# A change to a kernel

A Trainium2 kernel in raw Bass. Each change is traced through the code before it is run; then its result is given, and at the end why.

## The inputs

From the reference program:

~~~python
D_MODEL = 1024
BATCH = 1
SEQ = 1024
DEPTH = 1
HEAD_DIM = 64
N_SB_HEADS = 6
DIL_GROUPS = ((128, 1), (512, 4), (2048, 16))
HG = 2
N_DIL_HEADS = HG * len(DIL_GROUPS)
N_X_HEADS = 4
N_MEM = 256
D_FF = 2816
N_BUCKETS = 32
MAX_DISTANCE = 2048
Q_BLOCK = 128
EPS = 1e-6
N_BRANCH = 3
SB_W = N_SB_HEADS * HEAD_DIM
DIL_W = N_DIL_HEADS * HEAD_DIM
DIL_OUT_W = HG * HEAD_DIM
X_W = N_X_HEADS * HEAD_DIM
IN_COLS = 3 * SB_W + 3 * DIL_W + X_W + N_BRANCH * D_MODEL
kernel_name = "hybrid_gated_stickbreak_dilated_memory_macaron"
_drawn_inputs = setup_inputs
def setup_inputs(seed: int = 0) -> dict:
    key = jax.random.key(seed)
    ks = jax.random.split(key, 24)
    f32 = jnp.float32
    def w(k, shape, fan_in, mult=1.0):
        return jax.random.normal(k, shape, f32) * (mult * fan_in ** -0.5)
    def gain(k, shape):
        return 1.0 + 0.05 * jax.random.normal(k, shape, f32)
    return {
        "x": jax.random.normal(ks[0], (BATCH, SEQ, D_MODEL), f32),
        "mem": jax.random.normal(ks[1], (BATCH, N_MEM, D_MODEL), f32),
        "rel_bias": 0.2 * jax.random.normal(ks[2], (N_BUCKETS, N_DIL_HEADS), f32),
        "ffn1_norm": gain(ks[3], (DEPTH, D_MODEL)),
        "ffn1_w_gu": w(ks[4], (DEPTH, D_MODEL, 2 * D_FF), D_MODEL),
        "ffn1_w_down": w(ks[5], (DEPTH, D_FF, D_MODEL), D_FF),
        "mix_norm": gain(ks[6], (DEPTH, D_MODEL)),
        "mem_norm": gain(ks[7], (DEPTH, D_MODEL)),
        "w_in": w(ks[8], (DEPTH, D_MODEL, IN_COLS), D_MODEL),
        "w_mem_kv": w(ks[9], (DEPTH, D_MODEL, 2 * X_W), D_MODEL),
        "dil_q_gain": gain(ks[10], (DEPTH, HEAD_DIM)),
        "dil_k_gain": gain(ks[11], (DEPTH, HEAD_DIM)),
        "x_q_gain": gain(ks[12], (DEPTH, HEAD_DIM)),
        "x_k_gain": gain(ks[13], (DEPTH, HEAD_DIM)),
        "w_br_sb": w(ks[14], (DEPTH, SB_W, D_MODEL), SB_W),
        "w_br_dil": w(ks[15], (DEPTH, DIL_OUT_W, D_MODEL), DIL_OUT_W),
        "w_br_x": w(ks[16], (DEPTH, X_W, D_MODEL), X_W),
        "w_out": w(ks[17], (DEPTH, D_MODEL, D_MODEL), D_MODEL),
        "ffn2_norm": gain(ks[18], (DEPTH, D_MODEL)),
        "ffn2_w_gu": w(ks[19], (DEPTH, D_MODEL, 2 * D_FF), D_MODEL),
        "ffn2_w_down": w(ks[20], (DEPTH, D_FF, D_MODEL), D_FF),
    }
def setup_inputs(seed=0):
    import zlib
    import numpy as np
    out = dict(_drawn_inputs(seed))
    spreads = {}
    factors = {'rel_bias': 26.037,
     'ffn1_norm': 2.728,
     'mem_norm': 8.0,
     'dil_q_gain': 8.0,
     'dil_k_gain': 8.0,
     'x_q_gain': 8.0,
     'x_k_gain': 8.0,
     'ffn2_norm': 3.089}
    for name, (base, spread) in spreads.items():
        noise = np.random.default_rng([zlib.crc32(name.encode()), seed]).standard_normal(out[name].shape)
        drawn = base * np.exp(spread * noise) if base else spread * noise
        out[name] = jnp.asarray(drawn.astype(out[name].dtype))
    for name, factor in factors.items():
        out[name] = (out[name] * factor).astype(out[name].dtype)
    return out
~~~

## The kernel

This version passes the check below. Parts that the changes do not touch are left out, as marked.

~~~python
from contextlib import ExitStack
import numpy as np
import concourse.bass as bass
from concourse import mybir
P = 128
D = 1024
S = 1024
DT = D // P
FF = 2816
FT = FF // P
MEM = 256
MB = MEM // P
# ... lines 13 to 33 left out
BR_OF = ((0, 3), (3, 4), (4, 6))
BR_TURN = (0, 2, 1)
MERGE = [(0, b) for b in range(3)] + [(1, b) for b in range(3)]
MERGE += [(m, 3 + b) for m in range(2) for b in BR_TURN]
MERGE += [(m, b) for m in range(2, DT) for b in (0, 1, 2, 3, 5, 4)]
FILL = 4
HI_AT = (0, 1, 2, 5, 3, 4)
def merge_count(m, b):
    return MERGE.index((m, b)) + 1
def merge_pair(m, b):
    c = MERGE.index((m, b))
    return 2 if c < FILL else c % 4 if c < FILL + 2 else (0, 1, 3, 2)[(c + 2) % 4]
def merge_free(m, b):
    c, pair = MERGE.index((m, b)), merge_pair(m, b)
    return max((i + 1 for i in range(c) if merge_pair(*MERGE[i]) == pair), default=0)
def merge_unit(m, b):
    if b < 3:
        return U_MERGE + 3 * m + b if m < 2 else U_MERGE + 4 * m + b
    return U_MERGE + 6 + m if m < 2 else U_MERGE + 4 * m + 3
DIL = ((128, 1), (512, 4), (2048, 16))
RES, NAT = 3 * P, 2 * P
DN = 32
TOE = 1408
TOE_KINDS = ((2, 0, 8, 256, 0), (1, 0, 8, 256, 256), (1, -4, 8, 256, 512), (1, 4, 8, 256, 768), (0, 128, 1, 384, 1024))
BIAS_AT = ((0, 0, P), (1, P, P), (2, 2 * P, P), (0, 3 * P, P), (3, 4 * P, P), (1, 5 * P, P), (4, 6 * P, 2 * P))
BIAS_W = 8 * P
F32 = mybir.dt.float32
F32R = mybir.dt.float32r
ALU = mybir.AluOpType
ACT = mybir.ActivationFunctionType
AX = mybir.AxisListType
PROJ = [("norm", MEM), ("norm", MEM), ("turn", MEM), ("turn", MEM)]
PROJ += [("copy", S), ("copy", S), ("turn", S)]
PROJ += [("norm", S)] * 6 + [("turn", S)] * 2
PR_SB, PR_DIL = 4, 7
def count_before(kinds, n):
    return sum(k in kinds for k, _ in PROJ[:n])
def kept_before(n):
    return count_before(("norm",), n) - count_before(("norm",), PR_DIL)
def aux_before(n):
    return count_before(("norm", "turn"), n)
def proj_unit(n):
    return U_MEM[n] if n < PR_SB else U_SB + n - PR_SB if n < PR_DIL else U_DIL + 1 + n - PR_DIL
def proj_pair(n):
    return 2 if n < PR_SB else n - PR_SB if n < PR_SB + 2 else 3 if n < PR_DIL else 2 + (n - PR_DIL) % 2
def proj_from(n):
    return 512 * (n % 2) if n < PR_SB else 0
def aux_pair(n):
    return proj_pair(n) if n >= PR_DIL else 3 if n < PR_SB else 2
PAIR_STEPS, SB_STEPS = 12, 36
def sb_step(s):
    p, i = divmod(s, PAIR_STEPS)
    c, j = (1, 7 - i) if i < 8 else (0, 11 - i)
    return p, c, j, max(j * P - 512 * c, 0)
def on_edge(s):
    return sb_step(s)[2] >= 4 * sb_step(s)[1]
def edges_before(s):
    return sum(on_edge(i) for i in range(s))
def chain_first(s):
    return s % PAIR_STEPS in (0, 8)
def chain_last(s):
    return s % PAIR_STEPS in (7, 11)
def chains_before(s):
    return sum(chain_last(i) for i in range(s))
BESIDE = 9
# ... lines 99 to 108 stand in the diff
    return (s - 28) // 2 if s >= 28 and s % 2 == 0 else None
def is_qk(half):
    return half is not None and half < 12 and half // 2 % 3 < 2
def halves_before(half, kind):
    return sum(kind(i) for i in range(half))
def layer(nc, x, mem, weights, gains, head_gains, rel_bias, consts, onehot, out):
    ctx = ExitStack()
    with ctx:
        base = -(-nc.sbuf_base // 64) * 64
        def at(name, off, shape, dt=F32):
            return nc.alloc_sbuf_tensor_at(name, shape, dt, offset=base + off)
        def sem(name):
            return ctx.enter_context(nc.semaphore(name))
        K = 1024
        XT = 0
        HH, HL = 32 * K, 64 * K
        RAW = 96 * K
        WH, WL = RAW + 4 * K * NRAW, RAW + 4 * K * (NRAW + NW)
        MISC = WL + 4 * K * NW
        AR = MISC + 7936
        xT = at("xT", XT, [P, DT, S])
        h_hi = at("h_hi", HH, [P, DT, S], F32R)
        h_lo = at("h_lo", HL, [P, DT, S], F32R)
        raw = at("raw", RAW, [P, NRAW, 1024])
        w_hi = at("w_hi", WH, [P, NW, 8, P], F32R)
        w_lo = at("w_lo", WL, [P, NW, 8, P], F32R)
        cst = at("cst", MISC, [P, 7, P])
        ident, _, _, ones, head_ones, sb_open, sb_shut = (cst[:, i, :] for i in range(7))
        mkT = at("mkT", MISC + 3584, [P, 2, MEM])
        mv = at("mv", MISC + 3584 + 2048, [P, MB, MEM])
        sm = MISC + 3584 + 4096
        g32 = at("g32", sm, [P, 4, DT])
        small = at("small", sm + 128, [P, 22])
        hg, m_ss, m_rs, x_low, x_den, x_rden = (small[:, i:i + w] for i, w in ((0, 4), (4, MB), (6, MB), (8, 4), (12, 4), (16, 4)))
        eps_d, eps_h = (small[:, i:i + 1] for i in range(20, 22))
        x_nat = at("x_nat", HH, [P, DT, 8, P])
        g_raw = at("g_raw", AR, [P, 4, DT])
        hg_raw = at("hg_raw", AR + 128, [P, 4])
        m_nat = at("m_nat", AR + 8 * K, [P, MB, D])
        m_sq = at("m_sq", AR + 44 * K, [P, D])
        mT = at("mT", AR + 24 * K, [P, DT, MEM])
        oh = at("oh", AR + 56 * K, [33, TOE])
        mT_hi = at("mT_hi", AR + 48 * K, [P, DT, MEM], F32R)
        mT_lo = at("mT_lo", AR + 24 * K, [P, DT, MEM], F32R)
        rel = at("rel", sm + 224, [33, 6])
        toe = at("toe", AR + 62 * K, [2, TOE])
        a_hi = at("a_hi", AR, [P, 2 * GT, S], F32R)
        a_lo = at("a_lo", AR + 16 * K, [P, 2 * GT, S], F32R)
        silu = at("silu", AR + 32 * K, [P, 2, S])
        glu = at("glu", AR + 40 * K, [P, 2, S])
        sq = at("sq", AR + 56 * K, [P, 2, S])
        acc = at("acc", AR + 64 * K, [P, S])
        rB = at("rB", AR + 68 * K, [P, S])
        pr_mem = [at(f"pr_mem{i}", AR + (4 + i) * K, [P, MEM]) for i in range(3)]
        pr_x = [at(f"pr_x{i}", AR + (56 + 4 * i) * K, [P, S]) for i in range(3)]
        sq_full, sq_lo = at("sq_full", XT + 28 * K, [P, S]), at("sq_lo", XT + 28 * K, [P, S], F32R)
        sq_hi = at("sq_hi", AR + 12 * K, [P, S], F32R)
        ones_r, head_r = at("ones_r", MISC + 3 * 512, [P, P], F32R), at("head_r", MISC + 4 * 512, [P, P], F32R)
        acc_hi = [None, at("acc_hi1", AR + 48 * K, [P, S], F32R), at("acc_hi2", AR, [P, S], F32R)]
        acc_lo = at("acc_lo", AR + 64 * K, [P, S], F32R)
        xq_sq_hi = at("xq_sq_hi", AR + 36 * K, [P, 2, 512], F32R)
        xq_kept_last = at("xq_kept_last", AR + 38 * K, [P, 512])
        xq_sq, xq_sq_lo = at("xq_sq", AR + 8 * K, [P, 2, 512]), at("xq_sq_lo", AR + 8 * K, [P, 2, 512], F32R)
# ... lines 172 to 249 left out
        xq_square, xq_sums, xq_kept, xq_ln, xq_rstd, xq_newton, xq_final = (
# ... lines 251 to 269 left out
        def at_turn(k, i, step=BODY):
            return k if i is None else step * i + k
# ... lines 272 to 293 left out
        def sb_weights_of(s):
            if s == SB_STEPS - 1:
# ... lines 296 to 366 left out
        def _(pool):
# ... lines 368 to 391 left out
            for s in range(SB_STEPS):
                if on_edge(s):
                    sb_mask(s)
                if xq_at(s) is not None:
                    xq_square_split(xq_at(s))
# ... lines 397 to 425 left out
        def _(act):
            def split_hi(k, i=None):
                if i is None and k >= UNITS:
# ... lines 429 to 566 left out
            ffn(0, U_LOOP1 - 2 * GT)
            act.preload_act_table_set("natural_log_exp_and_others")
            act.wait_ge(toe_out, 16)
            for hh in range(2):
                act.dma_start(toe_keep[hh], toe_row[hh:hh + 1, :].to_broadcast([P, TOE])).then_inc(toe_spread, 16)
            for k in range(DT):
                act.wait_ge(down_added, DT * (NGRP - 1) + k + 1)
                gain_hi(k, 1)
                square(1, k)
            split_hi(U_SB - 1 + AHEAD)
            sums_hi(1)
            act.wait_ge(h_ready, 16)
            act.wait_ge(sq_done, 16)
            act.dma_start(x_keep[:, :], xT[:, :, :].rearrange("p k s -> p (k s)")).then_inc(x_kept, 16)
            rstd(1)
            def d_evacuate(n):
                w = d_width(n)
                act.wait_ge(d_turned, n + 1)
                after(act, d_pv, n - 2)
                nc.scalar.activation(d_pT[:, n % 3, 0:w], bank(2 + n % 2)[:, 0:w], ACT.Copy).then_inc(d_pT_ready, 1)
            def sb_explog(s):
                l, z = sb_l[:, s % 2, :, sb_step(s)[3]:], sb_scores_of(s)[:, :, sb_step(s)[3]:]
                act.wait_ge(sb_z, s + 1)
                after(act, sb_lo, s - 1)
                nc.scalar.activation(l, z, ACT.Abs).then_inc(sb_abs, 1)
                act.wait_ge(sb_abs, s + 1)
                nc.scalar.activation(l, l, ACT.Exp, scale=-1.0).then_inc(sb_exp, 1)
                after(act, sb_av, s - 3)
                nc.scalar.activation(sb_weights_of(s)[:, :, sb_step(s)[3]:], z, ACT.Copy).then_inc(sb_kept, 1)
                act.wait_ge(sb_exp, s + 1)
                if on_edge(s):
                    act.wait_ge(sb_exp_masked, edges_before(s) + 1)
                nc.scalar.activation(l, l, ACT.Ln, bias=1.0).then_inc(sb_ln, 1)
            def sb_weights(s):
                a = sb_weights_of(s)[:, :, sb_step(s)[3]:]
                act.wait_ge(sb_added, s + 1)
                nc.scalar.activation(a, a, ACT.Exp).then_inc(sb_a_ready, 1)
            def qk_hi(half):
                b, cols = half_of(half)
                act.wait_ge(bs_copied, half + 1)
                nc.scalar.activation(qk_tile(half, 0), pr_x[b % 3][:, cols], ACT.Copy).then_inc(qk_hi_done, 1)
            def xq_squares(q):
                b, cols = half_of(12 + q)
                act.wait_ge(bs_copied, 12 + q + 1)
                after(act, xq_sums, q - 1)
                nc.scalar.activation(xq_sq[:, (q + 1) % 2, :], x_q[:, b - 6, cols], ACT.Square).then_inc(xq_square, 1)
                nc.scalar.activation(xq_sq_hi[:, (q + 1) % 2, :], x_q[:, b - 6, cols], ACT.Square).then_inc(xq_square_hi, 1)
            def xq_factor(q):
                cols = half_of(q)[1]
                act.wait_ge(xq_kept, q + 1)
                after(act, xq_final, q - 1)
                nc.scalar.activation(pr_x[1][:, cols], xq_sums_kept(q), ACT.Ln, bias=eps_h[:, 0:1]).then_inc(xq_ln, 1)
                act.wait_ge(xq_ln, q + 1)
                nc.scalar.activation(pr_x[1][:, cols], pr_x[1][:, cols], ACT.Exp, scale=-0.5).then_inc(xq_rstd, 1)
                act.wait_ge(xq_rstd, 2 * q + 1)
                nc.scalar.activation(pr_x[0][:, cols], pr_x[1][:, cols], ACT.Square).then_inc(xq_rstd, 1)
            projections(PR_SB, PR_DIL)
            act.wait_ge(x_kept, 16)
            sb_explog(0)
            sb_explog(1)
            for s in range(SB_STEPS):
                if s:
# ... lines 629 to 636 stand in the diff
                    xq_squares(xq_at(s + 2))
                if xq_at(s) in (0, 1, 2):
                    xq_factor(xq_at(s))
            sb_weights(SB_STEPS - 1)
            def x_exp(n):
                act.wait_ge(xa_low, n + 1)
                after(act, xa_turned, 2 * n)
                for b in range(4):
                    nc.scalar.activation(x_p[:, b, :], ps[:, 0, b * MEM:(b + 1) * MEM], ACT.Exp, bias=x_low[:, b:b + 1], scale=-1.0,
                                         accum_out=x_den[:, b:b + 1]).then_inc(xa_exp, 1)
            x_exp(0)
            for n in range(9):
                p = PR_DIL + n
                if n == 1:
                    act.wait_ge(xq_final, 4)
                if n == 0:
                    split_hi(proj_unit(p) + AHEAD)
                    xq_factor(3)
                if n < 8:
                    for b in range(MB):
                        act.wait_ge(xa_turned, 2 * n + b + 1)
                        after(act, xa_pv, n)
                        nc.scalar.activation(x_pT[:, b, :], ps[:, 1, 512 * b:512 * b + 512], ACT.Copy).then_inc(xa_pT, 1)
                if n:
                    proj_square(p - 1)
                if 0 < n < 8:
                    split_hi(proj_unit(p) + AHEAD)
                if n + 1 < 8:
                    x_exp(n + 1)
                if n:
                    proj_keep(p - 1)
                if n:
                    proj_rstd(p - 1)
            for n in range(DN):
                w = d_width(n)
                act.wait_ge(d_biased, n + 1)
                nc.scalar.activation(d_p[:, n % 3, 0:w], d_p[:, n % 3, 0:w], ACT.Exp, bias=d_stat(0, n), scale=-1.0,
                                     accum_out=d_stat(1, n)).then_inc(d_exp, 1)
                if n:
                    d_evacuate(n - 1)
                if n % 8 == 0:
                    split_hi(U_MERGE + n // 8 + AHEAD)
            d_evacuate(DN - 1)
            def o_hi(i):
                nc.scalar.activation(oM_hi[:, HI_AT[i], :], o_tile(i), ACT.Copy).then_inc(o_hi_done, 1)
            def gate_sigmoid(m, b):
                act.wait_ge(mg_taken, merge_count(m, b))
                nc.scalar.activation(gate_tile(m, b), gate_tile(m, b), ACT.Sigmoid).then_inc(gate_done, 1)
            split_hi(merge_unit(1, 1) + AHEAD)
            act.wait_ge(d_gaps, 2)
            nc.scalar.activation(d_w[:].rearrange("p g h c -> p (g h c)"), d_w[:].rearrange("p g h c -> p (g h c)"),
                                 ACT.Exp).then_inc(d_weighed, 1)
            act.wait_ge(d_pv, DN)
            for i in (0, 1, 2, 4, 5):
                o_hi(i)
            split_hi(merge_unit(1, 2) + AHEAD)
            for b in range(3):
                gate_sigmoid(0, b)
            for b in range(2):
                gate_sigmoid(1, b)
            act.wait_ge(d_o, 1)
            o_hi(3)
# ... lines 699 to 738 left out
        def _(dve):
            def split_lo(k, i=None):
                if i is None and k >= UNITS:
# ... lines 742 to 958 left out
            def sb_softplus(s):
                a = sb_step(s)[3]
                l, hi, lo = sb_l[:, s % 2, :, a:], sp_hi[:, s % 2, :, a:], sp_lo[:, s % 2, :, a:]
                dve.wait_ge(sb_kept, s + 1)
                dve.wait_ge(sb_ln, s + 1)
                if on_edge(s):
                    dve.wait_ge(sb_z_masked, edges_before(s) + 1)
                nc.vector.scalar_tensor_tensor(out=l, in0=sb_weights_of(s)[:, :, a:], scalar=0.0, in1=l,
                                               op0=ALU.max, op1=ALU.add).then_inc(sb_soft, 1)
                dve.wait_ge(sb_soft, s + 1)
                if s >= 2 and chain_last(s - 2):
                    dve.wait_ge(sb_tri, s - 1)
                elif s >= 2:
                    dve.wait_ge(sb_rest, rests_before(s - 1))
                nc.vector.tensor_copy(hi, l).then_inc(sb_hi, 1)
                dve.wait_ge(sb_hi, s + 1)
                nc.vector.tensor_tensor(lo, l, hi.bitcast(F32), ALU.subtract).then_inc(sb_lo, 1)
            def sb_add(s):
                a = sb_step(s)[3]
                dve.wait_ge(sb_tri, s + 1)
                w = sb_weights_of(s)[:, :, a:]
                nc.vector.tensor_tensor(w, w,
                                        ps[:, 2, :].rearrange("p (h c) -> p h c", h=2)[:, :, a:], ALU.add).then_inc(sb_added, 1)
            def sb_out(s):
                p, c, j, a = sb_step(s)
                dve.wait_ge(sb_av, s + 1)
                nc.vector.tensor_copy(o_sb[:, p, 512 * c:512 * c + 512], sb_out_bank).then_inc(sb_o, 1)
            def beside_copy(half):
                b, cols = half_of(half)
                if half % 2:
                    dve.wait_ge(unit_done, beside_unit(b) + 1)
                else:
                    dve.wait_ge(bs_done, b + 1)
                to = x_q[:, b - 6, cols] if b in (6, 7) else pr_x[b % 3][:, cols]
                if b < 6 and b % 3 == 0:
                    nc.vector.scalar_tensor_tensor(out=to, in0=beside_bank, scalar=HD ** -0.5, in1=rB[:, cols],
                                                   op0=ALU.mult, op1=ALU.mult).then_inc(bs_copied, 1)
                else:
                    nc.vector.tensor_tensor(to, beside_bank, rB[:, cols], ALU.mult).then_inc(bs_copied, 1)
            def qk_lo(half):
                b, cols = half_of(half)
                dve.wait_ge(qk_hi_done, 2 + halves_before(half + 1, is_qk))
                nc.vector.tensor_tensor(qk_tile(half, 1), pr_x[b % 3][:, cols], qk_tile(half, 0).bitcast(F32),
                                        ALU.subtract).then_inc(qk_done, 1)
            def v_out(half):
                b, cols = half_of(half)
                c = half % 2
                dve.wait_ge(bs_turned, halves_before(half + 1, is_v))
                to = sb_v[(1 + b // 3) % 2] if b < 6 else v_dil(0)
                nc.vector.tensor_copy(to[:, 4 * c:4 * c + 4, :],
                                      beside_bank.rearrange("p (b c) -> p b c", c=P)).then_inc(bs_v, 1)
            def xq_keep(q):
                dve.wait_ge(xq_sums, q + 1)
                if q == 2:
                    dve.wait_ge(xq_newton, 1)
                nc.vector.tensor_copy(xq_sums_kept(q), xq_bank(q)).then_inc(xq_kept, 1)
            def xq_scale(q):
                t, cols = half_of(q)
                sq, rs = pr_x[0][:, cols], pr_x[1][:, cols]
                dve.wait_ge(xq_rstd, 2 * q + 2)
                nc.vector.scalar_tensor_tensor(out=sq, in0=xq_sums_kept(q), scalar=HD * EPS, in1=sq,
                                               op0=ALU.add, op1=ALU.mult).then_inc(xq_newton, 1)
                nc.vector.scalar_tensor_tensor(out=x_q[:, t, cols], in0=x_q[:, t, cols], scalar=hg[:, 2:3], in1=rs,
                                               op0=ALU.mult, op1=ALU.mult).then_inc(xq_newton, 1)
                dve.wait_ge(xq_newton, 3 * q + 2)
                nc.vector.tensor_scalar(sq, sq, -0.5, 1.5, ALU.mult, ALU.add).then_inc(xq_newton, 1)
                dve.wait_ge(xq_newton, 3 * q + 3)
                nc.vector.tensor_tensor(x_q[:, t, cols], x_q[:, t, cols], sq, ALU.mult).then_inc(xq_final, 1)
            nc.vector.tensor_copy(tri[:], cst[:, 1:3, :]).then_inc(tri_ready, 1)
            projections(PR_SB, PR_DIL)
            dve.wait_ge(x_kept, 16)
            sb_softplus(0)
# ... lines 1031 to 1053 stand in the diff
            xq_scale(1)
            sb_out(SB_STEPS - 1)
            for n in range(9):
                p = PR_DIL + n
                behind = n > 1 and PROJ[p - 2][0] == "norm"
                if behind and PROJ[p - 1][0] == "turn":
                    proj_final(p - 2)
                if n:
                    proj_copy(p - 1)
                if behind and PROJ[p - 1][0] == "norm":
                    proj_final(p - 2)
                if n < 8:
                    split_lo(proj_unit(p) + AHEAD)
                if n == 0:
                    xq_scale(2)
                if n + 1 < 8:
                    x_lowest(n + 1)
                if n < 8:
                    pair, quarter = divmod(n, 4)
                    dve.wait_ge(xa_pv, n + 1)
                    nc.vector.tensor_copy(o_x[:, pair, 256 * quarter:256 * quarter + 256], bank(2)[:, 0:256]).then_inc(xa_o, 1)
                if n == 0:
                    xq_scale(3)
                if n + 1 < 8:
                    x_divide(n + 1)
                if 0 < n < 8 and PROJ[p - 1][0] == "turn":
                    proj_final(p - 1)
            def gate_scale(m, b):
                dve.wait_ge(unit_done, merge_unit(m, b) + 1)
                if m > 1:
                    dve.wait_ge(gated_sum, 2 * m)
                nc.vector.tensor_tensor(gate_tile(m, b), ps[:, merge_pair(m, b), :], rB[:], ALU.mult).then_inc(mg_taken, 1)
            def d_take(q):
                src, to = d_group(q)
                dve.wait_ge(d_pv, 8 * q + 8)
                nc.vector.tensor_copy(to, src).then_inc(d_taken, 1)
            for n in range(DN):
                w = d_width(n)
                if n == 0:
                    dve.wait_ge(bias_in[0], 16 * len(BIAS_AT))
                    dve.wait_ge(bias_in[1], 16 * len(BIAS_AT))
                dve.wait_ge(d_z, n + 1)
                after(dve, d_turned, n - 2)
                nc.vector.tensor_tensor_reduce(d_p[:, n % 3, 0:w], ps[:, 0, n % 2 * 512:n % 2 * 512 + w], d_bias(n), 1.0, 3e38,
                                               ALU.add, ALU.min, d_stat(0, n)).then_inc(d_biased, 1)
                if n == 1:
                    proj_final(len(PROJ) - 1)
                if n % 8 == 1:
                    if n > 8:
                        gate_scale(0, n // 8 - 1)
                    split_lo(U_MERGE + n // 8 + AHEAD)
                if n >= 10 and n % 8 == 2:
                    d_take((n - 10) // 8)
            def d_weigh():
                low12, low0 = d_st[:, 0, 0], d_st0[:, 0]
                den12, den0 = d_st[:, 1, 0], d_st0[:, 1]
                dve.wait_ge(d_st_in, 16)
                dve.wait_ge(d_biased, DN)
                nc.vector.tensor_tensor(d_low[:], low12, low0, ALU.min).then_inc(d_lowest, 1)
                dve.wait_ge(d_lowest, 1)
                nc.vector.tensor_tensor(d_w[:, 0], d_low[:], low12, ALU.subtract).then_inc(d_gaps, 1)
                nc.vector.tensor_tensor(d_w[:, 1], d_low[:], low0, ALU.subtract).then_inc(d_gaps, 1)
                dve.wait_ge(d_weighed, 1)
# ... lines 1117 to 1200 left out
        def _(pe):
            def mm(o, a, b, start, stop):
                return pe.matmul(o, a, b, start=start, stop=stop, skip_group_check=True)
            def product(pair, slot, hi, lo, width, tiles=DT, w0=0, there=None, k0=0, k1=None, read=None, to=0):
                halves = [(c, min(c + 512, width)) for c in range(0, width, 512)]
                for k in range(k0, tiles if k1 is None else k1):
# ... lines 1207 to 1214 left out
                    if read is not None and k < tiles - 1:
# ... lines 1216 to 1246 left out
            def gate_or_up_part(part, k, t, k0, k1):
                if k0 == 0:
                    pe.wait_ge(hi_done, k + 1)
                    after(pe, (gate_scaled, up_scaled)[part], t)
                for j in range(k0, k1):
                    high_high(part, k % NW, j)
                    high_rest(part, k % NW, j)
                if k0 == 0:
                    pe.wait_ge(split_done, k + 1)
                for j in range(k0, k1):
                    last = rest_high(part, k % NW, j, j == DT - 1)
                if k1 == DT:
# ... lines 1259 to 1268 left out
            def down(g, k, slot, i=None, finish=None):
# ... lines 1270 to 1277 left out
                pe.wait_ge(split_done, at_turn(k, i) + (GT if i is not None else 1))
# ... lines 1279 to 1281 left out
                if i is None:
# ... lines 1283 to 1290 left out
                for m in range(0 if i is not None else 2, DT):
                    pair = 2 + m % 2
                    if m >= 2 or i is None:
# ... lines 1294 to 1345 left out
            def proj(n, hi, lo, there=None, k0=0, k1=DT):
                kind, w = PROJ[n]
                if k0 == 0:
# ... lines 1349 to 1362 left out
                last = product(proj_pair(n), proj_unit(n) % NW, hi, lo, w, there=there, k0=k0, k1=k1, to=proj_from(n))
                if k1 == DT:
# ... lines 1365 to 1445 left out
                     there=(lambda k: pe.wait_ge(mT_split, k + 1)) if n == 0 else None)
            pe.wait_ge(ones_ready, 2)
            norm_sum(0)
            memory(0)
            memory(1)
            pe.wait_ge(newton, 1)
            proj_aux(0)
            memory(2)
            gate_or_up_part(0, U_FIRST[1][0], 1, 0, 4)
            proj_aux(1)
            gate_or_up_part(0, U_FIRST[1][0], 1, 4, DT)
            proj_aux(2)
            memory(3)
            gate_or_up_part(1, U_FIRST[1][1], 1, 0, 3)
            proj_aux(3)
            gate_or_up_part(1, U_FIRST[1][1], 1, 3, DT)
            pe.wait_ge(onehot_in, 16)
            pe.wait_ge(consts_ready, 4)
            pe.wait_ge(pr_final, PR_SB)
            for g, _, _, w, c in TOE_KINDS:
                last = mm(ps[0:2, 2 + c // 1024, c % 1024:c % 1024 + w], rel[:, 2 * g:2 * g + 2], oh[:, c:c + w], True, True)
            last.then_inc(toe_done, 1)
            ffn(0, U_LOOP1 - 2 * GT, 0)
            def sb_scores(s):
                p, c, j, a = sb_step(s)
                after(pe, sb_kept, s - 1)
                if s % PAIR_STEPS == 0:
                    pe.wait_ge(qk_done, 2 + 4 * p)
                for i, (k, q) in enumerate(((2, 0), (2, 1), (3, 0))):
                    for h in range(2):
                        r = h * HD
                        last = mm(ps[:, s % 2, 512 * h + a:512 * h + 512], sb_qk[r:r + HD, p % 2, k, j * P:(j + 1) * P],
                                  sb_qk[r:r + HD, p % 2, q, 512 * c + a:512 * c + 512], i == 0, i == 2)
                last.then_inc(sb_z, 1)
            def sb_within(s):
                a = sb_step(s)[3]
                if chain_first(s):
                    after(pe, sb_added, s)
                pe.wait_ge(sb_hi, s + 1)
                for h in range(2):
                    mm(carry(h)[:, a:], tri[:, 0, :], sp_hi[:, s % 2, h, a:], chain_first(s), False)
                pe.wait_ge(sb_lo, s + 1)
                for h in range(2):
                    last = mm(carry(h)[:, a:], tri[:, 0, :], sp_lo[:, s % 2, h, a:], False, True)
                last.then_inc(sb_tri, 1)
            def sb_carry(s):
                a = sb_step(s)[3]
                if chain_last(s):
                    return
                pe.wait_ge(sb_added, s + 1)
                for part in (sp_hi, sp_lo):
                    for h in range(2):
                        last = mm(carry(h)[:, a:], tri[:, 1, :], part[:, s % 2, h, a:], False, True)
                last.then_inc(sb_rest, 1)
            def sb_values(s):
                p, c, j, a = sb_step(s)
                if chain_first(s):
                    after(pe, sb_o, chains_before(s))
                if s % PAIR_STEPS == 0 and p:
                    pe.wait_ge(bs_v, 2 * p)
                pe.wait_ge(sb_a_ready, s + 1)
                for h in range(2):
# ... lines 1508 to 1526 stand in the diff
                if k == DT - 1:
                    last.then_inc(unit_done if half % 2 else bs_done, 1)
            def v_turn(half):
                c = half % 2
                pe.wait_ge(bs_copied, half + 1)
                for b in range(4):
                    last = pe.transpose(beside_bank[:, b * P:(b + 1) * P], pr_x[2][:, 512 * c + b * P:512 * c + (b + 1) * P], ident)
                last.then_inc(bs_turned, 1)
            def xq_sum(q):
                pe.wait_ge(xq_square, q + 1)
                if q < 3:
                    pe.wait_ge(bs_copied, 14 + q)
                else:
                    pe.wait_ge(sb_kept, SB_STEPS - 1)
                pe.wait_ge(xq_split, q + 1)
                mm(xq_bank(q), head_r[:], xq_sq_hi[:, (q + 1) % 2, :], True, False)
                mm(xq_bank(q), head_r[:], xq_sq_lo[:, (q + 1) % 2, :], False, True).then_inc(xq_sums, 1)
            proj(PR_SB, hh, hl)
            proj(PR_SB + 1, hh, hl, k1=1)
            norm_sum(1)
            proj(PR_SB + 1, hh, hl, k0=1)
            proj(PR_SB + 2, hh, hl)
            def x_scores(n):
                pair, quarter = divmod(n, 4)
                after(pe, xa_exp, 4 * n)
                if n % 2 == 0:
                    pe.wait_ge(xq_final, n // 2 + 1)
                for b in (0, 2, 1, 3):
                    r, q0 = b // 2 * HD, (2 * quarter + b % 2) * P
                    last = mm(ps[:, 0, b * MEM:(b + 1) * MEM], x_q[r:r + HD, pair, q0:q0 + P], mkT[r:r + HD, pair, :], True, True)
                last.then_inc(xa_z, 1)
            pe.wait_ge(tri_ready, 1)
            pe.wait_ge(pr_copied, PR_SB + 2)
            sb_scores(0)
            sb_scores(1)
# ... lines 1562 to 1592 stand in the diff
            def x_turn(n):
                pe.wait_ge(xa_prob, n + 1)
                after(pe, xa_pT, 2 * n)
                after(pe, xa_o, n)
                for mb in range(MB):
                    for b in range(4):
                        last = pe.transpose(ps[:, 1, mb * 512 + b * P:mb * 512 + (b + 1) * P], x_p[:, b, mb * P:(mb + 1) * P], ident)
                    last.then_inc(xa_turned, 1)
            def x_values(n):
                for mb in range(MB):
                    pe.wait_ge(xa_pT, 2 * n + mb + 1)
                    for head in range(2):
                        r, c = head * HD, n // 4 * P + head * HD
                        last = mm(bank(2)[r:r + HD, 0:256], mv[:, mb, c:c + HD], x_pT[:, mb, 256 * head:256 * head + 256],
                                  mb == 0, mb == MB - 1)
                last.then_inc(xa_pv, 1)
            def d_scores(n):
                _, i, residue = d_block(n)
                own, other = slice(i * P, (i + 1) * P), slice(i // 2 * 2 * P, (i // 2 * 2 + 2) * P)
                after(pe, d_biased, n)
                for head in range(2):
                    r = head * HD
                    if residue:
                        mm(bank(head)[:, 0:P], d_qk[r:r + HD, 2, own], d_qk[r:r + HD, 5, own], True, True)
                    else:
                        mm(bank(head)[:, 0:d_width(n)], d_qk[r:r + HD, 0, own],
                           d_qk[r:r + HD, 3, max(i - 1, 0) * P:(i + 1) * P], True, True).then_inc(d_z, 1)
                if residue:
                    for head in range(2):
                        r = head * HD
                        mm(bank(head)[:, P:RES], d_qk[r:r + HD, 1, own], d_qk[r:r + HD, 4, other], True, True).then_inc(d_z, 1)
            pe.wait_ge(sb_added, SB_STEPS)
            for n in range(8):
                if n == 1:
                    pe.wait_ge(sb_o, 6)
                    pe.wait_ge(bs_v, 6)
                proj(PR_DIL + n, hh, hl, k1=1)
                if n:
                    x_turn(n)
                proj(PR_DIL + n, hh, hl, k0=1, k1=DT // 2)
                if n == 0:
                    sb_values(SB_STEPS - 2)
                    sb_values(SB_STEPS - 1)
                if n == 0:
                    x_turn(n)
                if n < 7:
                    x_scores(n + 1)
                if n:
                    x_values(n)
                proj(PR_DIL + n, hh, hl, k0=DT // 2, k1=DT - 2)
                if n:
                    proj_aux(PR_DIL + n - 1)
                if n == 0:
                    x_values(n)
                proj(PR_DIL + n, hh, hl, k0=DT - 2)
            pe.wait_ge(xa_exp, 32)
            pe.wait_ge(pr_final, aux_before(PR_DIL + 6))
            d_scores(0)
            def d_turn(n):
                pe.wait_ge(d_exp, n + 1)
                after(pe, d_pT_ready, n - 1)
                for i in range(d_width(n) // P):
                    last = pe.transpose(bank(2 + n % 2)[:, i * P:(i + 1) * P], d_p[:, n % 3, i * P:(i + 1) * P], ident)
                last.then_inc(d_turned, 1)
            def d_values(n):
# ... lines 1658 to 1661 left out
                held = ((2, i), (1, i // 2 * 2), (1, i // 2 * 2 + 1)) if residue else [(0, kb) for kb in range(max(i - 1, 0), i + 1)]
                for j, (g, kb) in enumerate(held):
                    for head in range(2):
                        r = head * HD
                        last = mm(ps[r:r + HD, 3, i * P:(i + 1) * P], v_dil(g)[:, kb, r:r + HD],
                                  d_pT[:, (n + head) % 3, j * P:(j + 1) * P], j == 0, j == len(held) - 1)
                        if j == len(held) - 1:
                            last.then_inc(d_pv, 1)
            def gate_part(m, b, k0=0, k1=DT):
                u = merge_unit(m, b)
                if k0 == 0:
                    pe.wait_ge(split_done, u + 1)
                    after(pe, mg_taken, merge_free(m, b))
                last = product(merge_pair(m, b), u % NW, hh, hl, S, k0=k0, k1=k1)
                if k1 == DT:
# ... lines 1677 to 1695 left out
            def branches(m):
                u = merge_unit(m, 3)
                pe.wait_ge(split_done, u + 1)
                for b in BR_TURN:
# ... lines 1700 to 1704 left out
                    k0, k1 = BR_OF[b]
                    product(merge_pair(m, 3 + b), u % NW, lambda k: oM_hi[:, HI_AT[k0 + k], :], lambda k: oM_lo[:, k0 + k, :], S,
                            tiles=k1 - k0, w0=k0).then_inc(br_done if b != BR_TURN[2] else unit_done, 1)
# ... lines 1708 to 1809 left out
~~~

## The check

Each version is built for the chip and then run in the instruction-level simulator with its race detector on. The run must end, and the outputs must be finite and agree with the reference within bounds. A version can fail by a data race, a semaphore race, a deadlock, NaN or inf, wrong values, a read of memory that it has not written, or a refusal by the build. The simulator fills memory that was never written with NaN and refuses most reads of bytes that still belong to an earlier tile.

## Change 1, to the kernel above

~~~diff
--- before.py
+++ after.py
@@ -99,10 +99,8 @@
 assert 4 * BESIDE == SB_STEPS
 def beside_unit(b):
     return U_SB + 3 + b
-def beside_half(s):
-    return s // 2
 def half_done(s):
-    return s // 2 if s % 2 and s >= 0 else None
+    return s // 2 - 1 if s % 2 == 0 and s else None
 def is_v(half):
     return half is not None and half // 2 % 3 == 2
 def xq_at(s):
@@ -629,8 +627,8 @@
                     sb_weights(s - 1)
                 if s + 2 < SB_STEPS:
                     sb_explog(s + 2)
-                if is_qk(half_done(s - 1)):
-                    qk_hi(half_done(s - 1))
+                if is_qk(half_done(s)):
+                    qk_hi(half_done(s))
                 if s % 4 == 1:
                     split_hi(beside_unit(s // 4) + AHEAD)
                 if xq_at(s + 2) is not None and s + 2 < SB_STEPS:
@@ -1031,23 +1029,28 @@
             for s in range(SB_STEPS):
                 if s:
                     sb_add(s - 1)
-                if is_v(half_done(s - 1)):
-                    v_out(half_done(s - 1))
-                if xq_at(s - 4) == 0:
-                    xq_scale(0)
-                if xq_at(s) is not None:
+                if half_done(s) is not None:
+                    beside_copy(half_done(s))
+                if xq_at(s) in (2, 3):
+                    if xq_at(s) == 2:
+                        xq_scale(0)
+                    else:
+                        v_out(half_done(s))
                     xq_keep(xq_at(s))
                 if s + 1 < SB_STEPS:
                     sb_softplus(s + 1)
+                if xq_at(s) in (0, 1):
+                    xq_keep(xq_at(s))
+                if is_v(half_done(s)) and xq_at(s) is None:
+                    v_out(half_done(s))
                 if s % 4 == 2:
                     split_lo(beside_unit(s // 4) + AHEAD)
-                if is_qk(half_done(s - 1)):
-                    qk_lo(half_done(s - 1))
+                if is_qk(half_done(s)):
+                    qk_lo(half_done(s))
                 if s and chain_last(s - 1):
                     sb_out(s - 1)
-                if half_done(s) is not None:
-                    beside_copy(half_done(s))
             sb_add(SB_STEPS - 1)
+            beside_copy(2 * BESIDE - 1)
             x_lowest(0)
             v_out(2 * BESIDE - 1)
             x_divide(0)
@@ -1508,19 +1511,18 @@
                     r = h * HD
                     last = mm(sb_out_bank[r:r + HD, a:], sb_v[p % 2][:, j, r:r + HD], sb_weights_of(s)[:, h, a:], chain_first(s), j == 0)
                 last.then_inc(sb_av, 1)
-            def beside(s, i, j):
-                half = beside_half(s)
+            def beside(half, k0, k1):
                 b, cols = half_of(half)
-                u, k0 = beside_unit(b), 4 * (s % 2) + i
+                u = beside_unit(b)
                 if k0 == 0:
                     if half % 2 == 0:
                         pe.wait_ge(split_done, u + 1)
                     after(pe, bs_copied, half)
                     if half and is_v(half - 1):
                         pe.wait_ge(bs_v, halves_before(half, is_v))
-                    if xq_at(s) is not None:
-                        pe.wait_ge(xq_kept, xq_at(s) + 1)
-                for k in range(k0, k0 + j - i):
+                    if xq_at(2 * half) is not None:
+                        pe.wait_ge(xq_kept, xq_at(2 * half) + 1)
+                for k in range(k0, k1):
                     mm(beside_bank, w_hi[:, u % NW, k, :], hh(k)[:, cols], k == 0, False)
                     mm(beside_bank, w_hi[:, u % NW, k, :], hl(k)[:, cols], False, False)
                     last = mm(beside_bank, w_lo[:, u % NW, k, :], hh(k)[:, cols], False, k == DT - 1)
@@ -1562,31 +1564,30 @@
             proj_aux(PR_SB + 2)
             beside(0, 0, 3)
             for s in range(SB_STEPS):
-                odd = s % 2
+                odd, half = s % 2, s // 2
                 if odd:
-                    beside(s, -1, 2)
+                    k0, k1 = (3, 5) if s == 1 else (1, 4)
+                    beside(half, k0, k1)
                     sb_carry(s - 1)
-                    beside(s, 2, 4)
-                held = is_v(half_done(s - 1)) or xq_at(s) is not None
-                if s and not odd and not held:
-                    beside(s, 0, 2)
+                    beside(half, k1, 6)
+                if s and not odd:
+                    beside(half - 1, 6, 8)
                     sb_carry(s - 1)
                 if not odd and s + 2 < SB_STEPS:
                     sb_scores(s + 2)
                     sb_scores(s + 3)
-                if is_v(half_done(s - 1)):
-                    v_turn(half_done(s - 1))
+                if is_v(half_done(s)):
+                    v_turn(half_done(s))
                 if xq_at(s) is not None:
                     xq_sum(xq_at(s))
-                if held:
-                    sb_carry(s - 1)
                 if s and not odd:
                     sb_values(s - 2)
                     sb_values(s - 1)
-                    beside(s, 0 if held else 2, 3)
+                    beside(half, 0, 1)
                 if s == 0:
                     pe.wait_ge(pr_final, aux_before(PR_DIL))
                 sb_within(s)
+            beside(2 * BESIDE - 1, 6, 8)
             pe.wait_ge(xq_kept, 4)
             x_scores(0)
             v_turn(2 * BESIDE - 1)
~~~

### Trace

1. The hunks in order.
- Helpers: `beside_half` goes; `half_done(s)` now gives s//2 − 1 at even s > 0, else None.
- ACT: `qk_hi(half_done(s))` replaces `qk_hi(half_done(s - 1))`.
- DVE loop: `beside_copy` moves from the end of odd steps to just after `sb_add` on even ones. `xq_keep(0)` and `xq_keep(1)` and the ordinary `v_out` move behind `sb_softplus(s + 1)`. `xq_scale(0)` and `v_out(16)` sit in the branch for `xq_at(s) in (2, 3)`. `beside_copy(17)` follows the loop.
- PE `beside` takes (half, k0, k1); it touches `beside_bank`, `bs_done`, `unit_done`.
- PE loop: k ranges are redistributed, `held` goes, `sb_carry(s - 1)` always precedes `v_turn` and `xq_sum`, and `beside(17, 6, 8)` follows the loop.

2. K coverage. Half 0: `beside(0, 0, 3)` before the loop, s=1 gives 3..4 then 5, s=2 gives 6..7. Half 7: s=14 gives 0, s=15 gives 1..3 then 4..5, s=16 gives 6..7. Half 17: s=34 gives 0, s=35 gives 1..5, the line after the loop 6..7. Each half gets k=0..7 once, start at k=0. `if k == DT - 1` fires once per half, so `bs_done` and `unit_done` alternate as `beside_copy` expects.

3. Does anything enter `beside_bank` inside an open group? At even s, `beside(half - 1, 6, 8)` closes the old group, then `v_turn` and `xq_sum` run, then `beside(half, 0, 1)` opens the next. The Trainium skill says a first_mm clears the bits of a whole bank, but no other start lands in this bank between k=0 and k=7. It closes.

4. Is the bank protected between engines? `v_turn(half)` waits `bs_copied` half+1. `xq_sum(q)`, q<3, at s=28+2q waits `bs_copied` 14+q, the copy of half 13+q, just what `half_done(s)` names. `beside(half, 0, 1)` waits `bs_copied` half, the matching `bs_v` when the previous half is V, and `xq_kept` from `xq_at(2 * half) + 1`. Half 14 waits 1, half 17 waits 4; 2·17=34 gives q=3. At s=34 both `v_turn(16)` and `xq_sum(3)` run; the latter waits `sb_kept` 35. The line defining `xq_bank` is not printed. That wait, different from q<3, matches the score pair last read by step 34, and is unchanged.

5. Early trip s=2. DVE: `sb_add(1)` needs `sb_tri` 2 from PE s=1. `beside_copy(0)` needs `bs_done` 1, issued at the top of PE s=2. `sb_softplus(3)` needs `sb_rest` for carry(1), issued next once `sb_added` is 2. ACT does `sb_weights(1)`, then `sb_explog(4)`, which waits `sb_z` 5 (PE s=2), `sb_lo` 3 (DVE s=1) and `sb_av` 1 (`sb_values(0)`, PE s=2). Then `qk_hi(0)` waits `bs_copied` 1; DVE's `qk_lo(0)` follows. No cycle.

6. Can the V trips deadlock now that `v_out` follows softplus? At s=10 PE runs `beside(4, 6, 8)`, carry(9), scores(12) and (13), `v_turn(4)`, values(8) and (9), then `beside(5, 0, 1)` waiting `bs_v` 1. DVE must first finish `sb_softplus(11)`: it needs `sb_rest` of carry(9), already issued, and explog(11) from ACT s=9, whose `sb_av` 8 came at PE s=8. scores(12) needs `qk_done` 6, i.e. `qk_lo(3)` at DVE s=8. values(8) needs `sb_o` 1 from `sb_out(7)` at DVE s=8. At s=12 softplus(13) waits `sb_tri` 12 from PE s=11. The V deadlines hold too: values(24) at PE s=26 wants `bs_v` 4, reached at DVE s=24; scores(24) at s=22 wants `qk_done` 10, reached at s=20.

7. Trips 28 and 30. `xq_squares(0)` at ACT s=26 wants `bs_copied` 13, i.e. half 12, copied at DVE s=26. PE s=28: carry(27), scores(30) and (31), `xq_sum(0)`, values, then `beside(14, 0, 1)` on `xq_kept` 1. DVE needs softplus(29) first: explog(29) is ACT s=27, carry(27) is already ahead. ACT's `xq_factor(0)` comes after explog(30), whose `sb_lo` 29 is DVE s=27 and `sb_av` 27 is values(26), before the stall. At s=30 softplus(31) needs explog(31), whose `sb_av` 28 arrives at PE s=28. Both trips clear.

8. Trips 32 and 34. DVE s=32: `xq_scale(0)` waits `xq_rstd` 2 from ACT s=28; `xq_keep(2)` wants `xq_newton` 1, already raised, and `xq_sum(2)`. That needs the Pool split after mask(32); explog(32) was ACT s=30. scores(35) on PE wants `sb_kept` 34, ACT s=31. s=34: DVE copies half 16, waits `v_turn(16)`, then `xq_sums` 4. `xq_squares(3)` wanted `bs_copied` 16, DVE s=32; Pool masks 33 and 34 depend on explogs of ACT s=31 and 32. softplus(35) comes after and nothing in PE s=34 before `xq_sum(3)` asks for it.

9. Buffer reuse. `pr_x[0]` is rewritten by `beside_copy(6)` at s=14 after `qk_lo(0)` at s=2, which waited on `qk_hi`. `pr_x[2]`: `beside_copy(10)` at s=22 follows `v_out(4)`, which waited `bs_turned`. `sb_v[0]` is written at s=22 after `sb_out(11)` waited `sb_av` 12. `xq_kept_last` overlaps slot 1 of `xq_sq_hi` (38K to 40K); its last reader is `xq_sum(2)`, before `xq_sums` 4. The carry now runs earlier, yet still waits `sb_added`, so DVE's read of pair 2 is finished.

10. Weight slots. Unit b now ends at PE s=4b+4 rather than 4b+3. The next splits are ACT s=4b+5 and DVE s=4b+6, still later, so even a reuse of the slot just freed has no cycle. The split waits themselves are not printed. A unit's first use at s=4b waits `split_done`.

11. Tail. PE: within(35), `beside(17, 6, 8)`, `xq_kept` 4, `x_scores(0)` with `xq_final` 1 met at s=32, `v_turn(17)` on `bs_copied` 18. DVE: `sb_add(35)`, `beside_copy(17)` on `unit_done`, `x_lowest(0)`, `v_out(17)`. Each wait has an earlier producer.

12. No fault is found. The riskiest new access is PE reopening `beside_bank` in the same even step that copies, turns or sums it; `after(pe, bs_copied, half)` with the `bs_v` and `xq_kept` waits closes it. The forecast is a pass, with residual risk in unprinted lines.

Verdict before the run: it passes the check (chance of passing: 91 in 100).

### Result

The version passed the check.

## Why change 1 passed

A near version deadlocked:

~~~text
DeadlockException: Deadlock detected!
simulate(): machine quiescent with 20 timeline(s) still parked — deadlock:
  core 0 I-10395: parked on SemWait { wait: SyncWait { sync_type: semaphore, id: 124, ant_name: Some("split_done"), wait_mode: sem_ge_reg, wait_value: None, wait_reg: Some("SP_tmp_163") }, receive_overhead_ns: 0 }
  core 0 I-1187: parked on SemWait { wait: SyncWait { sync_type: semaphore, id: 199, ant_name: Some("xq_kept"), wait_mode: sem_ge_imm, wait_value: Some(3), wait_reg: None }, receive_overhead_ns: 4 }
[cut]
~~~

From that version to this one:

~~~diff
--- before.py
+++ after.py
@@ -1032,12 +1032,16 @@
                 if half_done(s) is not None:
                     beside_copy(half_done(s))
+                if xq_at(s) in (2, 3):
+                    if xq_at(s) == 2:
+                        xq_scale(0)
+                    else:
+                        v_out(half_done(s))
+                    xq_keep(xq_at(s))
                 if s + 1 < SB_STEPS:
                     sb_softplus(s + 1)
-                if xq_at(s) is not None:
+                if xq_at(s) in (0, 1):
                     xq_keep(xq_at(s))
-                if is_v(half_done(s)):
+                if is_v(half_done(s)) and xq_at(s) is None:
                     v_out(half_done(s))
-                if xq_at(s - 4) == 0:
-                    xq_scale(0)
                 if s % 4 == 2:
                     split_lo(beside_unit(s // 4) + AHEAD)
~~~

The easiest place to break is the vector queue at s=32, where `half_done(32)` is 15 and `xq_at(32)` is 2. `xq_keep(2)` executes `dve.wait_ge(xq_newton, 1)`, and the first increment of `xq_newton` comes from `xq_scale(0)` on the same queue. The code decides the case: that producer must be issued before the wait. Here `if xq_at(s) == 2:` calls `xq_scale(0)`, and `xq_keep(xq_at(s))` follows. Its own input, `xq_rstd` 2, comes from `xq_factor(0)` in ACT's step 28.

The near version issued `xq_keep(xq_at(s))` first and reached `if xq_at(s - 4) == 0:` only afterwards in the same step. The vector engine therefore waited for an increment behind itself. PE reached `beside(16, 0, 1)`, whose guard asks for `xq_at(32) + 1` = 3, the value of the printed `xq_kept` wait; `xq_factor(2)` on ACT asks for the same value, so the printed line may belong to either. The parked `split_done` wait is likely a consequence downstream; the cut message shows no `xq_newton` line.

At s=34 `v_out(16)` waits only for `v_turn(16)`, which PE issues before `xq_sum(3)`. `softplus(35)` follows, and no PE instruction up to `xq_sum(3)` in that step needs it. The original kernel also put `xq_scale(0)` ahead of `xq_keep(2)` at s=32.

The trace in hindsight. The forecast was right. Step 8 decided it: with `xq_scale(0)` first, `xq_keep(2)` finds `xq_newton` 1 "already raised", the one order that the near version lacked. Step 7 rightly cleared steps 28 and 30, where `xq_keep` after softplus has no such wait. Steps 3 and 4 rested on the unprinted `xq_bank`, and step 10 on unprinted split waits; the pass shows these raised no failure in the simulator. Step 12 named the reopened `beside_bank` as the riskiest access, whereas the near run points to the `xq_newton` order. Chip behaviour: not run.

To carry over. When calls on one engine's queue are moved, list each wait whose increment comes from the same queue, and check at the exact loop trip that the producer is still issued first, here `xq_scale(0)` before `xq_keep(2)` at s=32.
